# A change to a kernel

A Trainium2 kernel in raw Bass. Each change is traced through the code before it is run; then its result is given, and at the end why.

## The inputs

From the reference program:

~~~python
D_MODEL = 1024
BATCH = 1
SEQ = 256
DEPTH = 4
N_MIXERS = 3
EPS = 1e-6
SB_HEAD_DIM = 64
SB_HEADS = D_MODEL // SB_HEAD_DIM
Q_BLOCK = 128
CHUNK = 128
SG_WIDTH = D_MODEL
SG_GROUPS = 8
SG_HEAD_DIM = SG_WIDTH // SG_GROUPS
SSM_GROUP = 16
SSM_GROUPS = D_MODEL // SSM_GROUP
SSM_STATE = 64
DT_MIN = 1e-3
DT_MAX = 1e-1
D_FF = 2816
CONV_K = 3
N_A = (DEPTH + 2) // 3
N_B = (DEPTH + 1) // 3
N_C = DEPTH // 3
DEPTH_2 = 1
GRID_W = 64
CTX_LEN = 256
ROPE_THETA = 10000.0
V_HEAD_DIM = 128
QK_NOPE_DIM = 128
QK_ROPE_DIM = 64
Q_LORA_RANK = 256
KV_LORA_RANK = 256
MLA_HEADS = D_MODEL // (2 * V_HEAD_DIM)
MLA_WIDTH = MLA_HEADS * V_HEAD_DIM
QK_HEAD_DIM = QK_NOPE_DIM + QK_ROPE_DIM
HGRN_KEY_DIM = 128
HGRN_VAL_DIM = 128
HGRN_HEADS = D_MODEL // (2 * HGRN_VAL_DIM)
HGRN_WIDTH = HGRN_HEADS * HGRN_KEY_DIM
CHUNK_2 = 64
MIX_WIDTH = MLA_WIDTH + HGRN_HEADS * HGRN_VAL_DIM
IN_COLS = sum(IN_SIZES)
D_FF_2 = -(-8 * D_MODEL // (3 * 256)) * 256
_drawn_inputs = setup_inputs
def setup_inputs(seed=0):
    out = dict(first_inputs(seed))
    for name, value in second_inputs(seed + 1).items():
        if name != "x":
            out[name + "_2"] = value
    return out
def setup_inputs(seed=0):
    import zlib
    import numpy as np
    out = dict(_drawn_inputs(seed))
    spreads = {}
    factors = {'sg_norm_g': 2.915,
     'ssm_lam_re': 8.0,
     'ssm_log_dt': 2.725,
     'ssm_b_re': 3.581,
     'ssm_b_im': 3.573,
     'ssm_c_re': 3.613,
     'ssm_c_im': 3.474,
     'ffn_conv_b': 4.426,
     'ctx_2': 4.007,
     'g_norm_mix_2': 3.686,
     'g_norm_ffn_2': 3.736,
     'g_q_norm_2': 8.0,
     'w_uq_2': 2.977,
     'g_kv_norm_2': 8.0,
     'lb_fwd_2': 7.446,
     'lb_bwd_2': 8.0,
     'g_hgrn_norm_2': 8.0}
    for name, (base, spread) in spreads.items():
        noise = np.random.default_rng([zlib.crc32(name.encode()), seed]).standard_normal(out[name].shape)
        drawn = base * np.exp(spread * noise) if base else spread * noise
        out[name] = __import__('jax').numpy.asarray(drawn.astype(out[name].dtype))
    for name, factor in factors.items():
        out[name] = (out[name] * factor).astype(out[name].dtype)
    return out
~~~

## The kernel

This version passes the check below. Parts that the changes do not touch are left out, as marked.

~~~python
from contextlib import ExitStack
import numpy as np
import concourse.bass as bass
from concourse import mybir
F32 = mybir.dt.float32
R32 = mybir.dt.float32r
BF16 = mybir.dt.bfloat16
ALU = mybir.AluOpType
ACT = mybir.ActivationFunctionType
AX = mybir.AxisListType
P = 128
T = 256
D = 1024
KT = D // P
EPS = 1e-6
UNIT = 2048
RING = 3
FF = 2816
FT = FF // P
# ... lines 20 to 39 left out
def quarters(d):
    first, second, whole = slice(0, CH // 2), slice(CH // 2, CH), slice(0, CH)
    return ((first, whole), (second, second)) if d == 0 else ((first, first), (second, whole))
def vector_columns():
    at, n = {}, 0
# ... lines 45 to 49 left out
        at[name] = n
        n += k
    return at, n
VC, NVEC = vector_columns()
GAINS = VC["sg_norm_g"]
CI, CNU, CNO, CON, CMK, CTR, CRT, CTB, CRO = 0, 128, 256, 384, 512, 640, 768, 832, 896
NCST = 960
QHEADS = 4
# ... lines 58 to 64 stand in the diff
        self.s = 0
        self.pp = 0
# ... lines 67 to 74 left out
        self.wide = 0
        self.free = 0
def program(nc, wst, mst, crow, vec, cst, xin, sgw, sgb, sbc, ctxin, ropes, out):
    with ExitStack() as ctx:
# ... lines 79 to 85 left out
        XH = sb("XH", [P, KT, 2 * T], R32)
        XL = sb("XL", [P, KT, 2 * T], R32)
# ... lines 88 to 90 left out
        AR = sb("AR", [P, 20480])
        VEC = sb("VEC", [P, NVEC])
        CST = sb("CST", [P, NCST])
# ... lines 94 to 98 left out
        SM = sb("SM", [P, 512])
        PS = ctx.enter_context(nc.psum_tensor("PS", [P, 8, 512], F32))
        def ar(off, *shape):
            n = int(np.prod(shape))
            v = AR[:, off:off + n]
            if len(shape) == 2:
                return v.rearrange("p (a b) -> p a b", b=shape[1])
            if len(shape) == 3:
                return v.rearrange("p (a b c) -> p a b c", b=shape[1], c=shape[2])
            return v
        ident, negU, negones, ones = (CST[:, o:o + P] for o in (CI, CNU, CNO, CON))
        tril = CST[:, CTR:CTR + P]
        rt = CST[:, CRT:CRT + 64]
        def vcol(name, i):
            return VEC[:, VC[name] + i:VC[name] + i + 1]
# ... lines 114 to 168 left out
        V2 = ar(0, 4, 512)
# ... lines 170 to 173 left out
        QN = ar(6144, QHEADS, T)
# ... lines 175 to 181 stand in the diff
        MW = 12288
# ... lines 183 to 200 stand in the diff
        EL = [SM[:, 80 + 16 * d:96 + 16 * d].rearrange("p (h c) -> p h c", c=4) for d in range(2)]
        names = ["const_in", "vec_in", "x_in", "sg_in", "s5_in", "w_hi", "w_lo", "w_used", "pp_taken",
                 "sq_ready", "norm_sum", "rms_ready", "rstd_ready", "xn_ready", "op_hi", "op_lo", "conv0",
# ... lines 204 to 217 left out
        S = {n: sem(n) for n in names}
# ... lines 219 to 221 left out
        def _(sp):
            sp.dma_start(VEC[:, 0:GAINS], vec[:, 0:GAINS]).then_inc(S["gain_in"], 16)
# ... lines 224 to 227 left out
            sp.dma_start(VEC[:, GAINS:], vec[:, GAINS:]).then_inc(S["vec_in"], 16)
            for u in range(1, RING):
                sp.dma_start(raw[:, u, :], wst[u]).then_inc(w_loaded[u], 16)
            def load(u0, j, it=None):
# ... lines 232 to 234 left out
                if is_mod(before):
                    sp.wait_ge(S["w_used"], before + 1 + step)
# ... lines 237 to 278 left out
        def _(act):
            t = Tally()
            def split_hi(s, it=None):
                u, r = unit_of(s), s % RING
                step = 0 if it is None else it
                act.wait_ge(w_loaded[u % RING], 16 * (u // RING + 1) + 16 * step)
                if s >= RING:
                    act.wait_ge(S["w_used"], unit_of(s - RING) + 1 + RING * step)
                act.activation(whi[:, r, :], raw[:, u % RING, :], ACT.Copy).then_inc(S["w_hi"], 1)
            def ahead(u):
                while t.s < limit(u) and t.s <= split_index(u) + 2:
                    split_hi(t.s)
                    t.s += 1
            def used(u, step=0):
                act.wait_ge(S["w_used"], u + 1 + step)
# ... lines 294 to 495 left out
            def turned(ph):
                if ph == 0:
                    act.wait_ge(S["s5_set"], 1)
                act.wait_ge(S["s5_turned"], ph + 1)
                for ri in range(2):
                    act.activation(BX[ph][ri], PS[:, 2 * ri:2 * ri + 2, :].rearrange("p a (k n) -> p (a k) n", n=P),
                                   ACT.Copy).then_inc(S["s5_b"], 1)
# ... lines 503 to 536 left out
            def last_mixer():
                def wide(n):
                    return 4 + 2 * (n % 2)
                def taken(dst, src, **kw):
                    act.activation(dst, src, ACT.Copy, **kw).then_inc(S["wide_taken"], 1)
                    t.wide += 1
                def step():
                    ahead(t.u)
                    used(t.u)
                    t.u += 1
                act.wait_ge(S["lb_d"], 1)
                act.activation(LBD, LBD, ACT.Exp).then_inc(S["lb_e"], 1)
                for i, (c, n) in enumerate(((CKV, 512), (CQ, T))):
                    step()
                    b = wide(t.wide)
                    if i == 0:
                        taken(c, PS[:, b:b + 2, :])
                    else:
                        taken(c, PS[:, b, :].rearrange("p (a b) -> p a b", a=2))
                    act.wait_ge(S["wide_taken"], t.wide)
                    if i == 1:
                        act.wait_ge(S["csum"], 1)
# ... lines 559 to 572 stand in the diff
                act.activation(QN, PS[:, 0:2, :].rearrange("p a (b c) -> p (a b) c", b=2), ACT.Copy, scale=scale)\
                    .then_inc(S["q_out"], 1)
                act.activation(QR[0:64], PS[0:64, 2:4, :].rearrange("p a (b c) -> p (a b) c", b=2), ACT.Copy,
                               scale=scale).then_inc(S["q_out"], 1)
                ahead(t.u)
                for i in range(4):
                    if i < 3:
                        act.wait_ge(S["kv_part"], i + 1)
                    else:
                        used(t.u)
                    b = wide(t.wide)
# ... lines 584 to 643 stand in the diff
                    act.activation(W2[:, 512 * b:512 * b + 512], PS[:, b, :], ACT.Square).then_inc(S["h_sq"], 1)
                for b in range(2):
                    act.wait_ge(S["h_sum"], b + 1)
                    act.activation(W3[:, 512 * b:512 * b + 512], PS[:, 2 + b, :], ACT.Sqrt, bias=vcol("eps", 0),
                                   scale=1.0 / P).then_inc(S["h_rms"], 1)
                for b in range(2):
                    act.wait_ge(S["h_y"], 3 + b)
                    act.activation(XH[:, 4 + 2 * b:6 + 2 * b, 0:T],
                                   W1[:, 512 * b:512 * b + 512].rearrange("p (h t) -> p h t", h=2), ACT.Copy)\
                        .then_inc(S["op_hi"], 1)
# ... lines 654 to 666 left out
            act.activation(DT, DT, ACT.Exp).then_inc(S["s5_dt"], 1)
# ... lines 668 to 692 left out
        def _(dve):
            t = Tally()
            def split_lo(s, it=None):
                u, r = unit_of(s), s % RING
                step = 0 if it is None else it
                dve.wait_ge(S["w_hi"], s + 1 + RING * step)
                dve.tensor_tensor(wlo[:, r, :], raw[:, u % RING, :], whi[:, r, :].bitcast(F32), ALU.subtract)\
                    .then_inc(S["w_lo"], 1)
            def ahead(u):
                while t.s < limit(u) and t.s <= split_index(u) + 2:
                    split_lo(t.s)
                    t.s += 1
            def used(u):
                dve.wait_ge(S["w_used"], u + 1)
            def low(dst, src, hi, n):
                dve.wait_ge(S["op_hi"], n)
                dve.tensor_tensor(dst, src, hi.bitcast(F32), ALU.subtract).then_inc(S["op_lo"], 1)
# ... lines 710 to 1004 left out
            def link(ins):
                links[0] += 1
                ins.then_inc(S["link"], 1)
                dve.wait_ge(S["link"], links[0])
# ... lines 1009 to 1110 left out
            def last_mixer():
# ... lines 1112 to 1114 left out
                dve.tensor_tensor(LBD[:, :, :, 1], raw_lb[:, :, :, 1], LBM, ALU.subtract).then_inc(S["lb_d"], 1)
# ... lines 1116 to 1123 left out
                for i, (c, r, g) in enumerate(((CKV, RC, "g_kv"), (CQ, RQ, "g_q"))):
                    ahead(t.u)
                    t.u += 1
                    dve.wait_ge(S["crms"], i + 1)
                    dve.reciprocal(r, r).then_inc(S["crinv"], 1)
                    dve.wait_ge(S["crinv"], i + 1)
# ... lines 1130 to 1142 stand in the diff
                    dve.wait_ge(S["rot"], i + 1)
                    ta, tb = (v[:, 0:T] if i == 0 else v.rearrange("p (a b) -> p a b", a=4) for v in RT)
                    link(dve.tensor_tensor(ta, x, cc, ALU.mult))
# ... lines 1146 to 1252 stand in the diff
                            w = cols.stop - cols.start
                            ins = dve.tensor_tensor(a4(ATS[rr, d, c % 2, :])[:, :, cols], a4(PS[rr, 2 + d, 0:256])[:, :, cols],
# ... lines 1255 to 1260 stand in the diff
                    for d in range(2):
                        c = 3 - i if d else i
                        if i < 3:
                            dve.wait_ge(S["su_sum"], 2 * i + d + 1)
                            for h in range(4):
                                ins = dve.scalar_tensor_tensor(
# ... lines 1267 to 1272 stand in the diff
                    dve.wait_ge(S["h_sq"], b + 1)
                    dve.scalar_tensor_tensor(W1[:, 512 * b:512 * b + 512], PS[:, b, :], vcol("g_on", 0),
                                             hg[:, 512 * b:512 * b + 512], ALU.mult, ALU.mult)\
                        .then_inc(S["h_y"], 1)
                for b in range(2):
# ... lines 1278 to 1281 left out
                    dve.tensor_tensor(W1[:, c], W1[:, c], W3[:, c], ALU.mult).then_inc(S["h_y"], 1)
# ... lines 1283 to 1300 left out
            dve.tensor_copy(IDB[:, :], ident).then_inc(S["setup"], 1)
# ... lines 1302 to 1333 left out
        def _(pe):
            t = Tally()
            def product(dst, stat, mov, first, last, **kw):
                (sh, sl), (mh, ml) = stat, mov
                pe.matmul(dst, sh, mh, start=first, stop=False, **kw)
                pe.matmul(dst, sh, ml, start=False, stop=False, **kw)
                return pe.matmul(dst, sl, mh, start=False, stop=last, **kw)
            def w(slot, a, b):
                return whi[:, slot, a:b], wlo[:, slot, a:b]
            def x(k, a=0, b=T):
                return XH[:, k, a:b], XL[:, k, a:b]
# ... lines 1345 to 1367 left out
            def unit_ready(u):
                pe.wait_ge(S["w_lo"], split_index(u) + 1)
                return split_index(u) % RING
# ... lines 1371 to 1541 left out
            def last_mixer():
                def pair():
                    if t.wide == 0:
                        pe.wait_ge(S["pp_taken"], t.pp)
                    if t.wide >= 2:
                        pe.wait_ge(S["wide_taken"], t.wide - 1)
                    t.wide += 1
                    return 4 + 2 * ((t.wide - 1) % 2)
                def unit(kind, first=False):
                    b = pair()
                    slot = unit_ready(t.u)
                    if kind == "tokens":
                        for blk in range(4):
                            for k in range(KT):
                                mm = product(PS[:, b + blk // 2, (blk % 2) * 256:(blk % 2) * 256 + 256],
                                             x(k, blk * P, (blk + 1) * P), w(slot, k * 256, (k + 1) * 256),
                                             k == 0, k == KT - 1)
                    else:
                        n = 2 * T if kind == "both" else T
                        for m in range(2):
                            dst = PS[:, b + m, :] if kind == "both" else PS[:, b, m * T:(m + 1) * T]
                            for k in range(KT):
                                operand(first and m == 0, k)
                                mm = product(dst, w(slot, k * 256 + m * P, k * 256 + m * P + P), x(k, 0, n),
                                             k == 0, k == KT - 1)
                    mm.then_inc(S["w_used"], 1)
                    t.u += 1
                def csum(i, n):
                    pe.wait_ge(S["csq"], i + 1)
                    for k in range(2):
                        mm = pe.matmul(PS[:, i, 0:n], ones, CSQ[:, k, 0:n], start=(k == 0), stop=(k == 1))
# ... lines 1573 to 1583 stand in the diff
                    product(PS[0:64, b, :], w(slot, 64 * k, 64 * k + 64), x(k, 0, 512), k == 0, k == KT - 1)
                pe.wait_ge(S["cnormed"], 4)
                pe.wait_ge(S["crms"], 2)
# ... lines 1587 to 1593 left out
                mm.then_inc(S["w_used"], 1)
# ... lines 1595 to 1597 left out
                for i in range(4):
                    b = pair()
                    for j in range(2):
                        for k in range(2):
# ... lines 1602 to 1604 left out
                            else:
                                blk = 2 * (i - 2) + j
                                lhs, rhs = CKV[:, k, P * blk:P * blk + P], rw[:, D * k + 512:D * k + D]
                            mm = pe.matmul(PS[:, b + j, :], lhs, rhs, start=(k == 0), stop=(k == 1))
# ... lines 1609 to 1615 stand in the diff
                    mm = pe.matmul(PS[0:64, i, :], swap, QR[0:64, 2 * i:2 * i + 2, :], start=True, stop=True)
                mm.then_inc(S["rot"], 1)
                def item(i):
                    if i < 8:
# ... lines 1620 to 1626 stand in the diff
                        pe.matmul(PS[:, i % 2, :], QR[0:64, h, q], KPE[0:64, :], start=False, stop=True)\
                            .then_inc(S["mla_s"], 1)
                    if 1 <= i < 9:
                        j = i - 1
                        pe.wait_ge(S["mla_pn"], j + 1)
                        if j >= 1:
                            pe.wait_ge(S["mla_pt"], j)
                        for k in range(4):
                            mm = pe.transpose(PS[:, 2, k * P:(k + 1) * P], PB[:, j % 2, k * P:(k + 1) * P], ident)
                        mm.then_inc(S["mla_t"], 1)
                    if i >= 2:
                        j = i - 2
                        h = j // 2
                        pe.wait_ge(S["mla_pt"], j + 1)
# ... lines 1641 to 1674 stand in the diff
                for i in range(4):
                    for d in range(2):
                        c = 3 - i if d else i
# ... lines 1678 to 1684 stand in the diff
                                query = slice(tok.start + cols.start, tok.start + cols.stop)
                                mm = pe.matmul(
                                    PS[r.start + rows.start:r.start + rows.stop, 2 + d,
# ... lines 1688 to 1696 stand in the diff
                        c = 3 - i if d else i
                        r = slice(64 * (c % 2), 64 * (c % 2) + 64)
                        tok = slice(CH * c, CH * c + CH)
                        n = 2 * i + d + 1
                        pe.wait_ge(S["at_out"], n)
                        pe.wait_ge(S["s_ready"], n)
# ... lines 1703 to 1719 left out
                pe.wait_ge(S["op_lo"], t.op + 1)
                for part in range(2):
                    for n in range(2):
# ... lines 1723 to 1726 left out
                        for k in range(4 * part, 4 * part + 4):
                            if part and n == 0 and k % 2 == 0:
                                pe.wait_ge(S["op_lo"], t.op + k // 2)
# ... lines 1730 to 1849 left out
            def link(ins):
                links[0] += 1
                ins.then_inc(S["s5_step"], 1)
                pool.wait_ge(S["s5_step"], links[0])
# ... lines 1854 to 1971 left out
    both = np.stack([w_a.reshape(D, FT, P), w_g.reshape(D, FT, P)], axis=2).reshape(D, FT * 2 * P)
# ... lines 1973 to 1979 left out
def kernel(**inputs):
# ... lines 1981 to 1992 left out
    stream = [unit_pairs(a["sb_w_qkv"][0]), unit_pairs(a["sb_w_o"][0]), ffn[0],
# ... lines 1994 to 1997 left out
    col = lambda i, n: unit_pairs(win[:, i:i + n])
    rows = lambda w: w.reshape(-1, P, w.shape[1]).transpose(1, 0, 2).reshape(P, -1)
# ... lines 2000 to 2008 stand in the diff
    cw, cb = a["ffn_conv_w"], a["ffn_conv_b"]
# ... lines 2010 to 2058 left out
~~~

## The check

Each version is built for the chip and then run in the instruction-level simulator with its race detector on. The run must end, and the outputs must be finite and agree with the reference within bounds. A version can fail by a data race, a semaphore race, a deadlock, NaN or inf, wrong values, a read of memory that it has not written, or a refusal by the build. The simulator fills memory that was never written with NaN and refuses most reads of bytes that still belong to an earlier tile. The race detector takes semaphore waits and drains, with what follows from them, as order. Queue order serves between TensorE's matmuls and transposes, except in the row-tile case below; on another engine it does not order a compute instruction's write after an earlier compute instruction's read, whatever the distance. It also counts as data races, when nothing orders them, two engines on one PSUM bank and 32-partition quadrant, reads included; two matmuls from different row tiles of one tiling mode into one bank and quadrant; and two Pool instructions in which different Q7 cores both read or both write the same 16 partitions, the cores being counted from each operand's start partition. A wait on an engine's compute instruction covers its earlier compute instructions. Most reads of SBUF or PSUM bytes last written under another tensor's name are refused, padding included.

## Change 1, to the kernel above

~~~diff
--- before.py
+++ after.py
@@ -58,7 +58,8 @@
 NOPE, ROPE = 128, 64
 CH = 64
 IN0 = STARTS[13]
-RAW_USED = (IN0 + 4, IN0 + 5)
+RAW_USED = (IN0 + 6, IN0 + 7)
+ITEMS, OUT0 = IN0 + 8, IN0 + 14
 class Tally:
     def __init__(self):
         self.u = 0
@@ -175,7 +176,7 @@
         QR = ar(7168, QHEADS, T)
         GK = [ar(8192 + 4096 * d, 2, 4, T) for d in range(2)]
         GL = [ar(10240 + 4096 * d, 2, 4, T) for d in range(2)]
-        HV = ar(16384, 4, 512)
+        HV = ar(0, 4, 512)
         HQ = ar(18432, 4, T)
         HG = ar(19456, 4, T)
         CT = ar(8192, KT, T)
@@ -183,18 +184,20 @@
         CSQ = ar(MW, 2, 512)
         RC = ar(MW + 1024, 512)
         RQ = ar(MW + 1536, T)
-        PB = ar(MW, 2, 512)
-        PT = ar(MW + 1024, 2, 512)
+        PB = ar(4096, 2, 512)
+        PT = ar(5120, 512)
         RP = ar(MW + 2048, 2, T)
         RT = [AR[0:64, MW + 2560:MW + 3584], AR[0:64, 4096:5120]]
-        EQ = [ar(1024 * d, 4, T) for d in range(2)]
-        W1, W2, W3 = (AR[:, 2048 + 1024 * i:3072 + 1024 * i] for i in range(3))
-        M64 = ar(5120, 1024)
+        CB = [ar(o, 4, T) for o in (16384, 2048)]
+        CA1 = [ar(o, 4, T) for o in (17408, 8192)]
+        W1, W2, W3 = AR[:, 3072:4096], AR[:, 4096:5120], AR[:, 18432:19456]
+        M64 = VEC[:, VC["conv"]:VC["conv"] + 512]
         ST = ar(7168, 2, 4, P)
-        ATS = ar(2048, 2, 2, 256)
-        KDS = ar(3072, 2, 512)
+        ATS = ar(12288, 2, 2, 256)
+        KDS = ar(13312, 2, 512)
+        EQ, KA, RS = CB, CA1, CA1
         QA = [GL[d][:, 1] for d in range(2)]
-        KA = [GL[d][:, 0] for d in range(2)]
+        KD = [GL[d][:, 0] for d in range(2)]
         MX, NMX, PSM, PRS = (SM[:, 8 * i:8 * i + 8] for i in range(4))
         LBD = SM[:, 32:48].rearrange("p (d h r) -> p d h r", d=2, h=4)
         LBM, LBS, LBV, OML = (SM[:, 48 + 8 * i:56 + 8 * i].rearrange("p (d h) -> p d h", d=2) for i in range(4))
@@ -559,14 +562,62 @@
                     act.activation(CSQ[:, :, 0:n], c, ACT.Square).then_inc(S["csq"], 1)
                 act.activation(RC, PS[:, 0, :], ACT.Sqrt, bias=vcol("eps", 0), scale=1.0 / 256)\
                     .then_inc(S["crms"], 1)
-                for i in range(2):
+                def gates(d, i):
                     step()
                     b = wide(t.wide)
-                    taken(HV[:, :, 256 * i:256 * i + 256], PS[:, b:b + 2, :].rearrange("p a (c f) -> p (a c) f", c=2))
-                    if i == 0:
-                        act.wait_ge(S["csum"], 2)
-                        act.activation(RQ, PS[:, 1, 0:T], ACT.Sqrt, bias=vcol("eps", 0), scale=1.0 / 256)\
-                            .then_inc(S["crms"], 1)
+                    for s in range(2):
+                        a = act.activation(GK[d][:, s, 2 * i:2 * i + 2, :], PS[:, b:b + 2, s * T:(s + 1) * T], ACT.Copy)
+                    a.then_inc(S["wide_taken"], 1)
+                    t.wide += 1
+                def exps():
+                    act.preload_act_table_set("natural_log_exp_and_others")
+                def item(i):
+                    act.wait_ge(S["mla_mx"], i + 1)
+                    if i >= 2:
+                        act.wait_ge(S["mla_t"], i - 1)
+                    act.activation(PB[:, i % 2, :], PS[:, i % 2, :], ACT.Exp, bias=NMX[:, i:i + 1],
+                                   accum_out=PSM[:, i:i + 1]).then_inc(S["mla_p"], 1)
+                def logs(d):
+                    act.wait_ge(S["f_ready"], d + 1)
+                    act.activation(GL[d], GK[d], ACT.Ln).then_inc(S["lf_ready"], 1)
+                def context_decay(d):
+                    act.wait_ge(S["scan_r"], d + 1)
+                    act.activation(RS[d], RS[d], ACT.Exp).then_inc(S["exp_r"], 1)
+                def decays(d, part):
+                    b, mid = CB[d], GL[d][:, 1]
+                    if part == 0:
+                        act.wait_ge(S["d1_ready"], d + 1)
+                        act.activation(KA[d], mid, ACT.Exp, scale=-1.0).then_inc(S["e1_ready"], 1)
+                        last = 0 if d else CH - 1
+                        act.activation(EL[d], b.rearrange("p h (c t) -> p h c t", c=4)[:, :, :, last], ACT.Exp)\
+                            .then_inc(S["e1_ready"], 1)
+                    if part == 1:
+                        act.wait_ge(S["e1_ready"], 4 * d + 2)
+                        act.activation(mid, mid, ACT.Exp).then_inc(S["e1_ready"], 1)
+                        act.activation(b, b, ACT.Exp).then_inc(S["e1_ready"], 1)
+                    if part == 2:
+                        act.activation(GL[d][:, 0], GL[d][:, 0], ACT.Exp, scale=-1.0).then_inc(S["e2_ready"], 1)
+                gates(0, 0)
+                act.wait_ge(S["csum"], 2)
+                act.activation(RQ, PS[:, 1, 0:T], ACT.Sqrt, bias=vcol("eps", 0), scale=1.0 / 256)\
+                    .then_inc(S["crms"], 1)
+                gates(0, 1)
+                act.wait_ge(S["wide_taken"], 4)
+                act.activation(GK[0], GK[0], ACT.Sigmoid).then_inc(S["sig_ready"], 1)
+                ahead(t.u)
+                exps()
+                logs(0)
+                act.wait_ge(S["cnormed"], 4)
+                gates(1, 0)
+                ahead(t.u)
+                context_decay(0)
+                gates(1, 1)
+                ahead(t.u)
+                for part in range(3):
+                    decays(0, part)
+                act.wait_ge(S["wide_taken"], 6)
+                act.activation(GK[1], GK[1], ACT.Sigmoid).then_inc(S["sig_ready"], 1)
+                exps()
                 step()
                 taken(KPE[0:64], PS[0:64, wide(t.wide), :])
                 scale = float(NOPE + ROPE) ** -0.5
@@ -584,60 +635,41 @@
                     dst = KN if i < 2 else V2
                     taken(dst[:, 2 * (i % 2):2 * (i % 2) + 2, :], PS[:, b:b + 2, :])
                 t.u += 1
-                def item(i):
-                    act.wait_ge(S["mla_mx"], i + 1)
-                    if i >= 2:
-                        act.wait_ge(S["mla_t"], i - 1)
-                    act.activation(PB[:, i % 2, :], PS[:, i % 2, :], ACT.Exp, bias=NMX[:, i:i + 1],
-                                   accum_out=PSM[:, i:i + 1]).then_inc(S["mla_p"], 1)
-                n = 0
-                for i in range(6):
-                    step()
+                split_hi(t.s)
+                t.s += 1
+                act.wait_ge(S["roped"], 2)
+                logs(1)
+                for i in range(9):
+                    if i < 8:
+                        item(i)
+                    if i % 2 == 0 and i:
+                        n = i // 2 - 1
+                        used(ITEMS + n)
+                        dst = HQ if n < 2 else HG
+                        taken(dst[:, 2 * (n % 2):2 * (n % 2) + 2, :],
+                              PS[:, wide(t.wide), :].rearrange("p (a b) -> p a b", a=2))
+                        split_hi(t.s)
+                        t.s += 1
+                    if i == 2:
+                        context_decay(1)
+                    if i >= 6:
+                        decays(1, i - 6)
+                t.u = ITEMS + 4
+                for i in range(2):
+                    used(t.u)
+                    t.u += 1
                     b = wide(t.wide)
-                    if i < 4:
-                        dst = HQ if i < 2 else HG
-                        taken(dst[:, 2 * (i % 2):2 * (i % 2) + 2, :], PS[:, b, :].rearrange("p (a b) -> p a b", a=2))
-                    else:
-                        for s in range(2):
-                            a = act.activation(GK[0][:, s, 2 * (i % 2):2 * (i % 2) + 2, :],
-                                               PS[:, b:b + 2, s * T:(s + 1) * T], ACT.Copy)
-                        a.then_inc(S["wide_taken"], 1)
-                        t.wide += 1
-                    for _ in range(2 if i < 4 else 0):
-                        item(n)
-                        n += 1
+                    taken(HV[:, :, 256 * i:256 * i + 256], PS[:, b:b + 2, :].rearrange("p a (c f) -> p (a c) f", c=2))
+                    if i == 0:
+                        act.wait_ge(S["wide_taken"], t.wide - 1)
+                        act.activation(HG, HG, ACT.Silu).then_inc(S["hg_ready"], 1)
+                        split_hi(t.s)
+                        t.s += 1
                 act.wait_ge(S["mla_om"], 8)
-                for i in range(2):
-                    step()
-                    b = wide(t.wide)
-                    for s in range(2):
-                        a = act.activation(GK[1][:, s, 2 * i:2 * i + 2, :], PS[:, b:b + 2, s * T:(s + 1) * T], ACT.Copy)
-                    a.then_inc(S["wide_taken"], 1)
-                    t.wide += 1
-                act.activation(HG, HG, ACT.Silu).then_inc(S["hg_ready"], 1)
                 for k in range(4):
                     a = act.activation(XH[:, k, 0:T], QN[:, k, :], ACT.Copy)
                 a.then_inc(S["op_hi"], 1)
-                act.wait_ge(S["wide_taken"], t.wide)
-                for d in range(2):
-                    act.activation(GK[d], GK[d], ACT.Sigmoid).then_inc(S["sig_ready"], 1)
-                act.preload_act_table_set("natural_log_exp_and_others")
-                for d in range(2):
-                    act.wait_ge(S["f_ready"], d + 1)
-                    act.activation(GL[d], GK[d], ACT.Ln).then_inc(S["lf_ready"], 1)
-                for d in range(2):
-                    act.wait_ge(S["scan_r"], d + 1)
-                    act.activation(W1, W1, ACT.Exp).then_inc(S["exp_r"], 1)
-                    act.wait_ge(S["d1_ready"], d + 1)
-                    act.activation(QA[d].rearrange("p h t -> p (h t)"), W2, ACT.Exp).then_inc(S["e1_ready"], 1)
-                    act.activation(EQ[d].rearrange("p h t -> p (h t)"), W1, ACT.Exp).then_inc(S["e1_ready"], 1)
-                    last = 0 if d else CH - 1
-                    act.activation(EL[d], W1.rearrange("p (h c t) -> p h c t", h=4, c=4)[:, :, :, last], ACT.Exp)\
-                        .then_inc(S["e1_ready"], 1)
-                    act.wait_ge(S["e1_ready"], 4 * d + 3)
-                    act.activation(W2, W2, ACT.Exp, scale=-1.0).then_inc(S["e1_ready"], 1)
-                    act.activation(W3, W3, ACT.Exp, scale=-1.0).then_inc(S["e2_ready"], 1)
-                t.u = IN0 + 14
+                t.u = OUT0
                 ahead(t.u)
                 act.wait_ge(S["h_out"], 1)
                 for b in range(2):
@@ -1130,13 +1162,94 @@
                     for k in range(2):
                         dve.scalar_tensor_tensor(c[:, k, :], c[:, k, :], vcol(g, k), r, ALU.mult, ALU.mult)\
                             .then_inc(S["cnormed"], 1)
+                def rates(d):
+                    dve.wait_ge(S["sig_ready"], d + 1)
+                    for h in range(4):
+                        g = GK[d][:, :, h, :]
+                        ins = dve.tensor_scalar(g, g, OML[:, d, h:h + 1], LBV[:, d, h:h + 1], ALU.mult, ALU.add)
+                    ins.then_inc(S["f_ready"], 1)
+                def maximum(i):
+                    dve.wait_ge(S["mla_s"], i + 1)
+                    link(dve.reduce_max(MX[:, i:i + 1], PS[:, i % 2, :], AX.X))
+                    dve.tensor_scalar(NMX[:, i:i + 1], MX[:, i:i + 1], -1.0, None, ALU.mult).then_inc(S["mla_mx"], 1)
+                def weights(j):
+                    dve.wait_ge(S["mla_p"], j + 1)
+                    link(dve.reciprocal(PRS[:, j:j + 1], PSM[:, j:j + 1]))
+                    dve.tensor_scalar(PB[:, j % 2, :], PB[:, j % 2, :], PRS[:, j:j + 1], None, ALU.mult)\
+                        .then_inc(S["mla_pn"], 1)
+                def turned(j):
+                    dve.wait_ge(S["mla_t"], j + 1)
+                    dve.tensor_copy(PT, PS[:, 2, :]).then_inc(S["mla_pt"], 1)
+                def mixed(j):
+                    dve.wait_ge(S["mla_o"], j + 1)
+                    dve.tensor_copy(QN[:, j // 2, (j % 2) * P:(j % 2 + 1) * P], PS[:, 3, 0:P]).then_inc(S["mla_om"], 1)
+                def context_sums(d, part):
+                    if part == 0:
+                        dve.wait_ge(S["lf_ready"], d + 1)
+                        link(dve.tensor_scalar(GK[d], GK[d], -1.0, 1.0, ALU.mult, ALU.add))
+                    for h in (2 * part, 2 * part + 1):
+                        for half in range(2):
+                            lo = P * ((1 - half) if d == 0 else half)
+                            first = lo + P - 1 if d == 0 else lo
+                            before = first + 1 if d == 0 else first - 1
+                            init = RS[d][:, h, before:before + 1] if half else 0.0
+                            g, o = GL[d][:, 1, h, lo:lo + P], RS[d][:, h, lo:lo + P]
+                            if d == 0:
+                                g, o = g[:, ::-1], o[:, ::-1]
+                            link(dve.tensor_tensor_scan(o, ones, g, init, ALU.mult, ALU.add))
+                    if part == 1:
+                        dve.tensor_tensor(RS[d], RS[d], GL[d][:, 1], ALU.subtract).then_inc(S["scan_r"], 1)
+                def context_keys(d):
+                    dve.wait_ge(S["exp_r"], d + 1)
+                    dve.tensor_tensor(GK[d][:, 1], GK[d][:, 1], RS[d], ALU.mult).then_inc(S["kw_ready"], 1)
+                    dve.wait_ge(S["kw_ready"], d + 1)
+                def chunk_sums(d):
+                    for h in range(0, 4, 2):
+                        o, l = (v[:, h:h + 2, :].rearrange("p h t -> p (h t)") for v in (CB[d], GL[d][:, 0]))
+                        if d:
+                            o, l = o[:, ::-1], l[:, ::-1]
+                        ins = dve.tensor_tensor_scan(o, M64, l, 0.0, ALU.mult, ALU.add)
+                    link(ins)
+                def differences(d):
+                    b = CB[d].rearrange("p h (c t) -> p (h c) t", t=CH)
+                    mid, end = (CH // 2, 0) if d else (CH // 2 - 1, CH - 1)
+                    for tt, at in ((GL[d][:, 1], mid), (GL[d][:, 0], end)):
+                        ins = dve.tensor_tensor(tt.rearrange("p h (c t) -> p (h c) t", t=CH), b,
+                                                b[:, :, at:at + 1].broadcast_to([P, 16, CH]), ALU.subtract)
+                        if at == mid:
+                            link(ins)
+                    ins.then_inc(S["d1_ready"], 1)
+                def queries(d):
+                    dve.wait_ge(S["e1_ready"], 4 * d + 4)
+                    dve.wait_ge(S["wide_taken"], 13)
+                    link(dve.tensor_tensor(QA[d], QA[d], HQ, ALU.mult))
+                    link(dve.tensor_tensor(EQ[d], EQ[d], HQ, ALU.mult))
+                def keys(d):
+                    dve.wait_ge(S["e2_ready"], d + 1)
+                    link(dve.tensor_tensor(KA[d], KA[d], GK[d][:, 0], ALU.mult))
+                    dve.tensor_tensor(KD[d], KD[d], GK[d][:, 0], ALU.mult).then_inc(S["qk_ready"], 1)
+                    dve.wait_ge(S["qk_ready"], d + 1)
+                link(dve.memset(M64, 1.0))
+                link(dve.memset(M64.rearrange("p (a b) -> p a b", b=CH)[:, :, 0:1], 0.0))
+                rates(0)
                 ahead(t.u)
                 t.u += 1
+                context_sums(0, 0)
+                context_sums(0, 1)
                 ahead(t.u)
                 t.u += 1
+                chunk_sums(0)
+                context_keys(0)
+                differences(0)
+                ahead(t.u)
+                t.u += 1
+                rates(1)
+                keys(0)
                 cos, sin = RP[0:64, 0, :], RP[0:64, 1, :]
                 def b4(v):
                     return v.unsqueeze(1).broadcast_to([64, 4, T])
+                ahead(t.u)
+                t.u += 1
                 for i, (x, rot, cc, ss) in enumerate((
                         (KPE[0:64, 0:T], PS[0:64, 2, 0:T], cos, sin),
                         (QR[0:64], PS[0:64, 0:2, :].rearrange("p a (b c) -> p (a b) c", b=2), b4(cos), b4(sin)))):
@@ -1146,107 +1259,45 @@
                     link(dve.tensor_tensor(tb, rot, ss, ALU.mult))
                     dve.tensor_tensor(x, ta, tb, ALU.add).then_inc(S["roped"], 1)
                     dve.wait_ge(S["roped"], i + 1)
-                def item(i):
+                for i in range(10):
                     if i < 8:
-                        dve.wait_ge(S["mla_s"], i + 1)
-                        link(dve.reduce_max(MX[:, i:i + 1], PS[:, i % 2, :], AX.X))
-                        dve.tensor_scalar(NMX[:, i:i + 1], MX[:, i:i + 1], -1.0, None, ALU.mult)\
-                            .then_inc(S["mla_mx"], 1)
+                        maximum(i)
+                    if i >= 2:
+                        mixed(i - 2)
                     if 1 <= i < 9:
-                        j = i - 1
-                        dve.wait_ge(S["mla_p"], j + 1)
-                        link(dve.reciprocal(PRS[:, j:j + 1], PSM[:, j:j + 1]))
-                        dve.tensor_scalar(PB[:, j % 2, :], PB[:, j % 2, :], PRS[:, j:j + 1], None, ALU.mult)\
-                            .then_inc(S["mla_pn"], 1)
-                        dve.wait_ge(S["mla_t"], j + 1)
-                        dve.tensor_copy(PT[:, j % 2, :], PS[:, 2, :]).then_inc(S["mla_pt"], 1)
-                    if i >= 2:
-                        j = i - 2
-                        dve.wait_ge(S["mla_o"], j + 1)
-                        dve.tensor_copy(QN[:, j // 2, (j % 2) * P:(j % 2 + 1) * P], PS[:, 3, 0:P])\
-                            .then_inc(S["mla_om"], 1)
-                n = 0
-                for i in range(6):
-                    ahead(t.u)
-                    t.u += 1
-                    for _ in range(2 if i < 4 else 1):
-                        item(n)
-                        n += 1
-                for i in range(2):
-                    ahead(t.u)
-                    t.u += 1
-                dve.wait_ge(S["op_hi"], t.op + 1)
-                dve.wait_ge(S["mla_om"], 8)
-                for k in range(4):
-                    ins = dve.tensor_tensor(XL[:, k, 0:T], QN[:, k, :], XH[:, k, 0:T].bitcast(F32), ALU.subtract)
-                ins.then_inc(S["op_lo"], 1)
-                link(dve.memset(M64, 1.0))
-                link(dve.memset(M64.rearrange("p (a b) -> p a b", b=CH)[:, :, 0:1], 0.0))
-                for d in range(2):
-                    dve.wait_ge(S["sig_ready"], d + 1)
-                    for h in range(4):
-                        g = GK[d][:, :, h, :]
-                        ins = dve.tensor_scalar(g, g, OML[:, d, h:h + 1], LBV[:, d, h:h + 1], ALU.mult, ALU.add)
-                    ins.then_inc(S["f_ready"], 1)
-                for d in range(2):
-                    dve.wait_ge(S["lf_ready"], d + 1)
-                    link(dve.tensor_scalar(GK[d], GK[d], -1.0, 1.0, ALU.mult, ALU.add))
-                    t1 = W1.rearrange("p (h t) -> p h t", h=4)
-                    for h in range(4):
-                        for half in range(2):
-                            lo = P * ((1 - half) if d == 0 else half)
-                            first = lo + P - 1 if d == 0 else lo
-                            before = first + 1 if d == 0 else first - 1
-                            init = t1[:, h, before:before + 1] if half else 0.0
-                            g, o = GL[d][:, 1, h, lo:lo + P], t1[:, h, lo:lo + P]
-                            if d == 0:
-                                g, o = g[:, ::-1], o[:, ::-1]
-                            link(dve.tensor_tensor_scan(o, ones, g, init, ALU.mult, ALU.add))
-                    dve.tensor_tensor(t1, t1, GL[d][:, 1], ALU.subtract).then_inc(S["scan_r"], 1)
-                    dve.wait_ge(S["exp_r"], d + 1)
-                    dve.tensor_tensor(GK[d][:, 1], GK[d][:, 1], t1, ALU.mult).then_inc(S["kw_ready"], 1)
-                    dve.wait_ge(S["kw_ready"], d + 1)
-                    g = GL[d][:, 0].rearrange("p h t -> p (h t)")
-                    if d == 0:
-                        link(dve.tensor_tensor_scan(W1, M64, g, 0.0, ALU.mult, ALU.add))
-                    else:
-                        link(dve.tensor_tensor_scan(W1[:, ::-1], M64, g[:, ::-1], 0.0, ALU.mult, ALU.add))
-                    b = W1.rearrange("p (c t) -> p c t", t=CH)
-                    mid, end = (CH // 2, 0) if d else (CH // 2 - 1, CH - 1)
-                    for tt, at in ((W2, mid), (W3, end)):
-                        ins = dve.tensor_tensor(tt.rearrange("p (c t) -> p c t", t=CH), b,
-                                                b[:, :, at:at + 1].broadcast_to([P, 16, CH]), ALU.subtract)
-                        if at == mid:
-                            link(ins)
-                    ins.then_inc(S["d1_ready"], 1)
-                    dve.wait_ge(S["e1_ready"], 4 * d + 4)
-                    dve.wait_ge(S["e2_ready"], d + 1)
-                    link(dve.tensor_tensor(QA[d], QA[d], HQ, ALU.mult))
-                    link(dve.tensor_tensor(EQ[d], EQ[d], HQ, ALU.mult))
-                    link(dve.tensor_tensor(KA[d], W2.rearrange("p (h t) -> p h t", h=4), GK[d][:, 0], ALU.mult))
-                    dve.tensor_tensor(GK[d][:, 0], W3.rearrange("p (h t) -> p h t", h=4), GK[d][:, 0], ALU.mult)\
-                        .then_inc(S["qk_ready"], 1)
-                    dve.wait_ge(S["qk_ready"], d + 1)
+                        turned(i - 1)
+                    if i < 8:
+                        weights(i)
+                    if i < 2:
+                        context_sums(1, i)
+                    if i == 2 or i % 2 and i > 1:
+                        split_lo(t.s)
+                        t.s += 1
+                    if i == 4:
+                        context_keys(1)
+                        chunk_sums(1)
+                    if i == 5:
+                        differences(1)
+                    if i == 6:
+                        queries(0)
+                queries(1)
+                keys(1)
                 kwt = W1, W2
                 for d in range(2):
                     dve.wait_ge(S["kwt"], d + 1)
-                    dve.tensor_copy(kwt[d], PS[:, 4 + 2 * d:6 + 2 * d, :].rearrange("p a b -> p (a b)"))\
+                    dve.tensor_copy(kwt[d], PS[:, 2 * d:2 * d + 2, :].rearrange("p a b -> p (a b)"))\
                         .then_inc(S["kwt_out"], 1)
-                for d in range(2):
-                    dve.wait_ge(S["s0_sum"], d + 1)
-                    dve.tensor_copy(ST[:, d].rearrange("p h v -> p (h v)"), PS[:, 2 + d, :])\
-                        .then_inc(S["s_ready"], 1)
-                t.u = IN0 + 14
-                ahead(t.u)
+                t.u = OUT0
+                split_lo(t.s)
+                t.s += 1
                 link(dve.memset(ATS, 0.0))
                 n = 0
                 for i in range(4):
                     for d in range(2):
                         c = 3 - i if d else i
                         r = slice(64 * (c % 2), 64 * (c % 2) + 64)
-                        n += 1
                         mask = CST[r, CTB:CTB + CH] if d else tril[r, r]
-                        dve.wait_ge(S["at_sum"], n)
+                        dve.wait_ge(S["at_sum"], n + d + 1)
                         a4 = lambda v: v.rearrange("p (h t) -> p h t", h=4)
                         for rows, cols in quarters(d):
                             rr = slice(r.start + rows.start, r.start + rows.stop)
@@ -1255,6 +1306,15 @@
                                                     mask[rows, cols].unsqueeze(1).broadcast_to([CH // 2, 4, w]),
                                                     ALU.mult)
                         ins.then_inc(S["at_out"], 1)
+                    if i == 0:
+                        for d in range(2):
+                            dve.wait_ge(S["s0_sum"], d + 1)
+                            dve.tensor_copy(ST[:, d].rearrange("p h v -> p (h v)"), PS[:, 6 + d, :])\
+                                .then_inc(S["s_ready"], 1)
+                    for d in range(2):
+                        c = 3 - i if d else i
+                        r = slice(64 * (c % 2), 64 * (c % 2) + 64)
+                        n += 1
                         if i < 3:
                             dve.wait_ge(S["kd_sum"], n)
                             dve.tensor_copy(KDS[r, d, :], PS[r, 4 + d, :]).then_inc(S["kd_out"], 1)
@@ -1267,6 +1327,10 @@
                                     ST[:, d, h, :], ST[:, d, h, :], EL[d][:, h, c:c + 1],
                                     PS[:, 6 + d, h * P:(h + 1) * P], ALU.mult, ALU.add)
                             ins.then_inc(S["s_ready"], 1)
+                dve.wait_ge(S["op_hi"], t.op + 1)
+                for k in range(4):
+                    ins = dve.tensor_tensor(XL[:, k, 0:T], QN[:, k, :], XH[:, k, 0:T].bitcast(F32), ALU.subtract)
+                ins.then_inc(S["op_lo"], 1)
                 dve.wait_ge(S["hg_ready"], 1)
                 hg = HG.rearrange("p h t -> p (h t)")
                 for b in range(2):
@@ -1573,11 +1637,13 @@
                     mm.then_inc(S["csum"], 1)
                 unit("both", True)
                 t.op += KT
+                unit("one")
                 csum(0, 512)
-                unit("one")
-                unit("tokens")
+                unit("both")
                 csum(1, T)
-                unit("tokens")
+                unit("both")
+                for i in range(2):
+                    unit("both")
                 b = pair()
                 slot = unit_ready(t.u)
                 for k in range(KT):
@@ -1609,7 +1675,7 @@
                     mm.then_inc(S["kv_part"] if i < 3 else S["w_used"], 1)
                 t.u += 1
                 pe.wait_ge(S["q_out"], 2)
-                pe.wait_ge(S["wide_taken"], 5)
+                pe.wait_ge(S["wide_taken"], 7)
                 swap = CST[0:64, CRO:CRO + 64]
                 pe.matmul(PS[0:64, 2, 0:T], swap, KPE[0:64, 0:T], start=True, stop=True).then_inc(S["rot"], 1)
                 for i in range(2):
@@ -1620,7 +1686,7 @@
                         h, q = i // 2, slice((i % 2) * P, (i % 2 + 1) * P)
                         if i == 0:
                             pe.wait_ge(S["roped"], 2)
-                            pe.wait_ge(S["wide_taken"], 9)
+                            pe.wait_ge(S["wide_taken"], 11)
                         if i >= 2:
                             pe.wait_ge(S["mla_p"], i - 1)
                         pe.matmul(PS[:, i % 2, :], QN[:, h, q], KN[:, h, :], start=True, stop=False)
@@ -1641,34 +1707,43 @@
                         if j >= 1:
                             pe.wait_ge(S["mla_om"], j)
                         for k in range(4):
-                            mm = pe.matmul(PS[:, 3, 0:P], V2[:, k, h * P:(h + 1) * P],
-                                           PT[:, j % 2, k * P:(k + 1) * P], start=(k == 0), stop=(k == 3))
+                            mm = pe.matmul(PS[:, 3, 0:P], V2[:, k, h * P:(h + 1) * P], PT[:, k * P:(k + 1) * P],
+                                           start=(k == 0), stop=(k == 3))
                         mm.then_inc(S["mla_o"], 1)
-                n = 0
-                for i in range(6):
-                    unit("one" if i < 4 else "both")
-                    for _ in range(2 if i < 4 else 1):
-                        item(n)
-                        n += 1
-                for i in range(2):
-                    unit("both")
-                pe.wait_ge(S["wide_taken"], t.wide)
+                for i in range(10):
+                    item(i)
+                    if i < 8:
+                        if i % 2 == 0:
+                            b = pair()
+                            slot = unit_ready(t.u)
+                        for k in range(KT):
+                            m = i % 2
+                            mm = product(PS[:, b, m * T:(m + 1) * T], w(slot, k * 256 + m * P, k * 256 + m * P + P), x(k),
+                                         k == 0, k == KT - 1)
+                        if i % 2:
+                            mm.then_inc(S["w_used"], 1)
+                            t.u += 1
+                unit("tokens")
+                pe.wait_ge(S["mla_om"], 8)
                 for d in range(2):
                     pe.wait_ge(S["kw_ready"], d + 1)
                     for blk in range(2):
                         for h in range(4):
-                            mm = pe.transpose(PS[:, 4 + 2 * d + blk, h * P:(h + 1) * P],
+                            mm = pe.transpose(PS[:, 2 * d + blk, h * P:(h + 1) * P],
                                               GK[d][:, 1, h, blk * P:(blk + 1) * P], ident)
                     mm.then_inc(S["kwt"], 1)
-                kwt = W1, W2
-                for d in range(2):
-                    pe.wait_ge(S["kwt_out"], d + 1)
-                    for h in range(4):
-                        for blk in range(2):
-                            mm = pe.matmul(PS[:, 2 + d, h * P:(h + 1) * P],
-                                           kwt[d][:, blk * 512 + h * P:blk * 512 + (h + 1) * P],
-                                           HV[:, 2 + blk, h * P:(h + 1) * P], start=(blk == 0), stop=(blk == 1))
-                    mm.then_inc(S["s0_sum"], 1)
+                unit("tokens")
+                def start_states():
+                    kwt = W1, W2
+                    pe.wait_ge(S["wide_taken"], t.wide)
+                    for d in range(2):
+                        for h in range(4):
+                            for blk in range(2):
+                                mm = pe.matmul(PS[:, 6 + d, h * P:(h + 1) * P],
+                                               kwt[d][:, blk * 512 + h * P:blk * 512 + (h + 1) * P],
+                                               HV[:, 2 + blk, h * P:(h + 1) * P], start=(blk == 0), stop=(blk == 1))
+                        mm.then_inc(S["s0_sum"], 1)
+                pe.wait_ge(S["kwt_out"], 2)
                 kw = dict(skip_group_check=True)
                 for b in range(2):
                     pe.matmul(PS[:, b, :], ZB[:, 0:P], ZB[:, :], start=True, stop=False, **kw)
@@ -1678,7 +1753,7 @@
                         r = slice(64 * (c % 2), 64 * (c % 2) + 64)
                         tok = slice(CH * c, CH * c + CH)
                         if i == 0:
-                            pe.wait_ge(S["s_ready"], 2)
+                            pe.wait_ge(S["qk_ready"], 2)
                         for h in range(4):
                             for rows, cols in quarters(d):
                                 key = slice(tok.start + rows.start, tok.start + rows.stop)
@@ -1688,9 +1763,15 @@
                                        h * CH + cols.start:h * CH + cols.stop],
                                     KA[d][:, h, key], QA[d][:, h, query], start=True, stop=True)
                         mm.then_inc(S["at_sum"], 1)
+                    if i == 0:
+                        start_states()
+                    for d in range(2):
+                        c = 3 - i if d else i
+                        r = slice(64 * (c % 2), 64 * (c % 2) + 64)
+                        tok = slice(CH * c, CH * c + CH)
                         if i < 3:
                             for h in range(4):
-                                mm = pe.matmul(PS[r, 4 + d, h * P:(h + 1) * P], GK[d][:, 0, h, tok], ident,
+                                mm = pe.matmul(PS[r, 4 + d, h * P:(h + 1) * P], KD[d][:, h, tok], ident,
                                                start=True, stop=True)
                             mm.then_inc(S["kd_sum"], 1)
                     for d in range(2):
@@ -2000,9 +2081,9 @@
     uq = wuq.reshape(256, 4, 192)
     uq = _np.concatenate([uq[:, :, :NOPE].reshape(256, -1), uq[:, :, NOPE:].reshape(256, -1)], axis=1)
     ukv = wukv.reshape(256, 4, 2, P).transpose(0, 2, 1, 3).reshape(256, D)
-    stream += [col(256, 256), col(0, 256), col(1088, 512),
+    stream += [col(256, 256), col(0, 256), col(2112, 512), col(2624, 512),
                _np.concatenate([rows(win[:, 512:576]), rows(uq)], axis=1)[None], rows(ukv)[None],
-               col(576, 512), col(1600, 512), col(2112, 512), col(2624, 512),
+               col(576, 512), col(1600, 512), col(1088, 512),
                unit_pairs(a["w_out_2"][0]), unit_ffn(a["w_up_2"][0], a["w_gate_2"][0], a["w_down_2"][0])]
     stream.append(_np.zeros((1, P, UNIT), _np.float32))
     stream = _np.concatenate(stream)
~~~

### Trace

1. Hunks in order.
 - Constants: `RAW_USED` moves to `IN0 + 6, IN0 + 7`; `ITEMS`, `OUT0` are new.
 - AR map: `HV` lies on `V2`; `PB`, `PT` at 4096 and 5120 (`PT` single); `CB`, `CA1`, `W1..W3`, `M64` (in VEC), `ATS`, `KDS`, `KD` are new or moved.
 - ACT: gate units early, `logs`, `context_decay`, `decays`; the item loop carries HQ/HG copies and explicit `split_hi`; HV comes last.
 - DVE: `rates`, `context_sums`, `chunk_sums`, `context_keys`, `differences`, `queries`, `keys`, with explicit `split_lo`; the scan tail is reordered.
 - PE: unit order, wait constants 7 and 11, half units between items, kwt in banks 0-3, s0 in banks 6-7.
 - Host: stream order.

2. Unit numbering. `col(256,256)` and `col(0,256)` are IN0+0 and 1; `col(2112,512)` 2, 3; `col(2624,512)` 4, 5; the two raw units 6, 7; `col(576)` 8, 9; `col(1600)` 10, 11; `col(1088)` 12, 13; w_out 14. These agree with `ITEMS`, `OUT0` and `RAW_USED`. Let base be the split index of IN0: units 0-5 are base..base+5 and, if the split index skips the two raw units, unit 8 is base+6.

3. Wide counts. ACT takes CKV 1, CQ 2, gates 3-6, KPE 7, KN/V2 8-11, HQ 12-13, HG 14-15, HV 16-17. PE waits 7 before `swap` and 11 before the items; DVE waits 13 in `queries`. All agree.

4. SBUF reuse. `HV` over `V2`: the tokens matmuls follow the last V2 matmul on PE, and `used(t.u)` covers both. `CB[1]` at 2048: the printed map leaves out KN's address; if it is 2048-4096, heads 0 and 1 are read by scores 0-3, and `chunk_sums(1)` follows `maximum(4)`, which waits `mla_s` 5. `CA1[1]` is `GK[0][:, 0]`, last read in `keys(0)`, which waits `qk_ready`. `GL[1]` lies over RP and RT[0]; `logs(1)` waits `roped` 2. `GK[1]` lies over CSQ, RC, RQ; `cnormed` 4 comes first. `ATS` over `GK[1][:, 0]` follows `qk_ready` 2; `KDS` over `GK[1][:, 1]` follows the kwt transposes through `kd_sum`. `W3` over `HQ` is written only in the tail. All close.

5. Single `PT`. `turned(j)` runs after `mixed(j-1)`, which waits `mla_o` j, so the previous PV has read PT. At trip i, PE needs `mla_pn` i from `weights(i-1)` and `mla_pt` i-1 from `turned(i-2)`, both one DVE trip earlier. No cycle at i = 0, 4 or 9.

6. Decays. `e1_ready` gets two increments in part 0 and two in part 1; the waits 4d+2 and 4d+4 match. The in-place exp of `mid` and `b` follows the wait that covers `KA` and `EL`. For d=1, `scan_r` 2 comes at DVE trip 1 and ACT needs it at trip 2; `d1_ready` 2 comes at trip 5 and is needed at trip 6.

7. PSUM tail. kwt writes banks 0-3 after `mla_om` 8; the zeroing and the at products follow `kwt_out` 2; s0 in banks 6 and 7 follows all 17 takes. `at_sum` is waited at n+d+1 with n = 2i, matching the PE order. Closed. Whether VEC's conv block has 512 columns stands in left-out lines.

8. Explicit splits. ACT makes one before the items, four at i = 2, 4, 6, 8, and one after HV's first copy. DVE mirrors them at i = 2, 3, 5, 7, 9 and before the scan tail. On that numbering, if both start at base+8, ACT's base+9 needs unit 8 used, and `used(ITEMS + 0)` at i=2 gives it; the last is base+13. For a start at base+8, DVE's last `ahead` has to be `ahead(IN0+5)`, that is, to base+7. This fits a DVE `t.u` that stands at IN0 at the norm trips.

9. The early phase on ACT. Loop trips call `ahead(IN0)` and `ahead(IN0+1)`; `gates(0, 0)` calls `ahead(IN0+2)`; `gates(0, 1)` calls `ahead(IN0+3)`, reaching base+5, and leaves `t.u` at IN0+4. After the sigmoid comes `ahead(t.u)`, before `exps()` and `logs(0)`. The bound is `t.s <= split_index(u) + 2` = base+6, which is unit IN0+8 if the split index skips the raw units 6 and 7. Can that split finish?

10. `split_hi` waits `w_loaded[u % RING]` for unit IN0+8. That load goes to the raw slot of IN0+5, since `RING` is 3. `split_lo(base+5)` reads that slot (`raw[:, u % RING, :]`), so the load has to follow it. SP's exact wait is left out, but a load without it would overwrite unread weights.

11. When does DVE run `split_lo(base+5)`? Norm trips, if `t.u` stands at IN0 there: `ahead(IN0)` to base+2 and `ahead(IN0+1)` to base+3. `rates(0)` waits `sig_ready` 1, which is met. Then, on that count, `ahead(IN0+2)` reaches base+4. Next is `context_sums(0, 0)`, whose first line is `dve.wait_ge(S["lf_ready"], d + 1)`. On that count, only the call after both context sums, `ahead(IN0+3)`, reaches base+5.

12. `lf_ready` 1 comes from `act.activation(GL[d], GK[d], ACT.Ln)` in `logs(0)`, queued behind ACT's `ahead(IN0+4)`. The ring: ACT waits for the load of unit 8, the load waits for `w_lo` base+6, DVE waits `lf_ready`, and ACT has not issued it. The Trainium skill says any semaphore wait of a DMA is held on the issuing sequencer, so SP stops too. PE reaches unit 5 and waits `w_lo` base+6 as well, so it cannot help.

13. Could the old order show that this is harmless? There, if the split index skipped the raw units 4 and 5, `ahead(IN0+3)` on ACT reached base+5 = unit 7, whose slot waited for raw unit 4; PE needed `wide_taken` 3 and `cnormed` 4 for it, and no log, so the chain ended. The new chain has the log between DVE and its next split.

14. What could lift it: a `limit(IN0+4)` of at most base+6, or a DVE `t.u` one unit ahead. `limit` and DVE lines 1116-1123 are left out. Step 8, with its start at base+8, needs DVE at base+8 after its last `ahead`, so on that count no cap may hold at IN0+5. The four DVE `ahead` calls after the norm trips would map to units 2-5 on that count.

15. Later ACT calls: on that numbering, `ahead(IN0+5)` reaches unit 9, which waits for raw unit 6 to be used. PE needs `wide_taken` 5 for that, which is available there if step 12 did not stop first.

16. Weighing: layout, counts, banks and the item pipeline close. The one open chain is ACT's early `ahead` before `logs(0)` against DVE's `split_lo(base+5)` behind `lf_ready`. If the left-out helpers are plain, it stops on every schedule, before any value is wrong. The forecast is a deadlock, with doubt resting on `limit` and on DVE's starting unit.

Verdict before the run: it deadlocks (chance of passing: 42 in 100).

### Result

The version passed the check. It also gave the right result on a Trainium2 chip.

## Why change 1 passed

A near version failed with a data race:

~~~text
RaceCondition: Single-core race (core 0)
READ(AR) without proper synchronization with prior op WRITE(AR) which is Activation instruction #827, but this READ is only synchronized with Activation instructions through #824.
Prior Instruction I-1742 : ACT Activation wait:S[w_used]>=208 out=[dt.float32@AR_set+19968:[[20480, 128], [1, 512]]] in=[dt.float32@PS_set+2048:[[4096, 128], [1, 512]], 0, 1, 0] func=ActivationFunctionType.Copy  update:S[wide_taken]++1
Current Instruction I-1749 : ACT Activation out=[dt.float32@AR_set+19456:[[20480, 128], [1, 1024]]] in=[dt.float32@AR_set+19456:[[20480, 128], [1, 1024]], 0, 1, 0] func=ActivationFunctionType.Silu  update:S[hg_ready]++1
~~~

From that version to this one:

~~~diff
--- before.py
+++ after.py
@@ -662,4 +662,5 @@
                     taken(HV[:, :, 256 * i:256 * i + 256], PS[:, b:b + 2, :].rearrange("p a (c f) -> p (a c) f", c=2))
                     if i == 0:
+                        act.wait_ge(S["wide_taken"], t.wide - 1)
                         act.activation(HG, HG, ACT.Silu).then_inc(S["hg_ready"], 1)
                         split_hi(t.s)
~~~

The passing version orders the HG copies before the in-place Silu on the same ACT queue. HG starts at 19456. The last copy, n = 3 in the item loop, writes `HG[:, 2:4]` at 19968 as the 15th `wide_taken` increment. The first HV copy is the 16th, so `act.wait_ge(S["wide_taken"], t.wide - 1)` waits for 15 and covers both HG copies. It does not need to cover the HV copy, which touches other bytes.

The near version lacks only that line. Its message names the pair. I-1742 writes 512 columns at `AR_set+19968` and increments `wide_taken`. I-1749 is the Silu over 1024 columns at `AR_set+19456`, synchronized only through ACT instruction #824, while the write is #827.

The deciding rule comes from the message: ACT queue order alone does not order this read after the earlier write. The Trainium skill's VectorE page supports a semaphore there, measuring stale same-engine reads, one case being a ScalarE accumulator output used as the next op's scale. Whether this pair, with instructions between, would go stale on a chip is not run.

The trace in hindsight. No step visited `act.activation(HG, HG, ACT.Silu)`. Step 3 counted HG as takes 14-15 and HV as 16-17, but never asked which wait puts take 15 before that read. The printed `t.wide - 1`, equal to 15, answers it.

Steps 12 and 16 were wrong. "ACT waits for the load of unit 8" assumed that the split index skips the raw units; it does not, so base+6 is unit IN0+6, whose load goes to the raw slot of IN0+3, and DVE runs `split_lo(base+3)` before it waits `lf_ready`. Step 11 took the norm trips as `ahead(IN0)` and `ahead(IN0+1)`; the left-out DVE lines make these two calls first, so the trips are `ahead(IN0+2)` and `ahead(IN0+3)` and reach base+5 before the `lf_ready` wait. The pass proves that the ring does not close. Step 16's "on every schedule" rested on guesses about left-out lines, which were never checked, and its forecast of a deadlock was false.

To carry over. When a change moves an in-place ScalarE activation near the copies that fill its buffer, count the semaphore value of the last copy and check that a wait reaches it before the read. Before calling a look-ahead split a deadlock, check which unit it stands for and whether its loop bound lets it be issued at all.
